# A change to a kernel

A Trainium2 kernel in Tile. Each change is traced through the code before it is run; then its result is given, and at the end why.

## The inputs

From the reference program:

~~~python
D_MODEL = 1024
BATCH = 1
SEQ = 1024
DEPTH = 1
CTX_LEN = 256
GRID_W = 64
SSM_CH_PER_GROUP = 16
SSM_GROUPS = 32
SSM_WIDTH = SSM_GROUPS * SSM_CH_PER_GROUP
SSM_STATE = 64
SSM_DT_MIN = 1e-3
SSM_DT_MAX = 1e-1
HEAD_DIM = 64
N_Q_HEADS = 8
N_KV_HEADS = 2
Q_PER_KV = N_Q_HEADS // N_KV_HEADS
ATTN_WIDTH = N_Q_HEADS * HEAD_DIM
KV_WIDTH = N_KV_HEADS * HEAD_DIM
WINDOW = 128
ATTN_BLOCK = WINDOW
ROPE_BASE = 10000.0
ROPE_PAIRS_PER_AXIS = HEAD_DIM // 4
IN_COLS = SSM_WIDTH + ATTN_WIDTH + 2 * KV_WIDTH + 2 * D_MODEL
N_EXPERTS = 32
TOP_K = 4
D_EXPERT = D_MODEL
SWIGLU_LIMIT = 7.0
SWIGLU_ALPHA = 1.702
MOE_BLOCK = 128
LN_EPS = 1e-5
DEEPNORM_ALPHA = (2 * DEPTH) ** 0.25
DEEPNORM_BETA = (8 * DEPTH) ** -0.25
NEG_INF = -1e30
kernel_name = 'hybrid_s5_swa_moe_prefix_layer'
~~~

The reference program's inputs, by name, type and shape:

~~~text
x: float32 [1, 1024, 1024]
c: float32 [1, 1024]
ctx: float32 [1, 256, 1024]
c_ctx: float32 [1024]
ln_in_g: float32 [1024]
ln_in_b: float32 [1024]
w_mod: float32 [1, 1024, 6144]
b_mod: float32 [1, 6144]
w_in: float32 [1, 1024, 3328]
ssm_lam_re: float32 [1, 2, 32, 64]
ssm_lam_im: float32 [1, 2, 32, 64]
ssm_log_step: float32 [1, 2, 32]
ssm_b_re: float32 [1, 2, 32, 64, 16]
ssm_b_im: float32 [1, 2, 32, 64, 16]
ssm_c_re: float32 [1, 2, 32, 16, 64]
ssm_c_im: float32 [1, 2, 32, 16, 64]
ssm_d: float32 [1, 32, 16]
w_glu: float32 [1, 512, 512]
b_glu: float32 [1, 512]
attn_sink: float32 [1, 8]
w_ssm_out: float32 [1, 512, 1024]
w_att_out: float32 [1, 512, 1024]
w_o: float32 [1, 1024, 1024]
ln1_g: float32 [1, 1024]
ln1_b: float32 [1, 1024]
w_router: float32 [1, 1024, 32]
b_router: float32 [1, 32]
w_gate_up: float32 [1, 32, 1024, 2048]
b_gate_up: float32 [1, 32, 2048]
w_down: float32 [1, 32, 1024, 1024]
b_down: float32 [1, 32, 1024]
ln2_g: float32 [1, 1024]
ln2_b: float32 [1, 1024]
~~~

## The kernel

This version passes the check below. Parts that the changes do not touch are left out, as marked.

~~~python
import math
from contextlib import ExitStack
import numpy as np
import concourse.bass as bass
from concourse import mybir
F32 = mybir.dt.float32
F32R = mybir.dt.float32r
BF16 = mybir.dt.bfloat16
I32 = mybir.dt.int32
U32 = mybir.dt.uint32
ACTF = mybir.ActivationFunctionType
ALU = mybir.AluOpType
# ... lines 13 to 15 left out
D = 1024
# ... lines 17 to 39 left out
def mm3(nc, out, lhs, rhs, nk, lsel, rsel, start=True, stop=True):
    lh, ll = lhs
    rh, rl = rhs
    for k in range(nk):
        last = stop and k == nk - 1
        nc.tensor.matmul(out, lhsT=lsel(lh, k), rhs=rsel(rh, k), start=start and k == 0, stop=False)
        nc.tensor.matmul(out, lhsT=lsel(lh, k), rhs=rsel(rl, k), start=False, stop=False)
        nc.tensor.matmul(out, lhsT=lsel(ll, k), rhs=rsel(rh, k), start=False, stop=last)
# ... lines 48 to 63 left out
def ln_stats(nc, pool, src, mv, tag):
    st = pool.tile([128, 2, 6], F32, tag=tag + "st", name=tag + "st")
    for j in range(2):
        nc.vector.bn_stats(st[:, j, :], src[:, j * 512:(j + 1) * 512])
    nc.vector.bn_aggr(mv, st.rearrange("p a b -> p (a b)"))
def body(tc, a, o):
    nc = tc.nc
    K = Ctx()
    es = ExitStack()
    with es:
        cst = es.enter_context(tc.tile_pool(name="cst", bufs=1))
        dram = es.enter_context(tc.tile_pool(name="dram", bufs=1, space=DRAM))
        K.ident = cst.tile([128, 128], F32, name="ident")
        nc.sync.dma_start(out=K.ident, in_=a["ident"])
        K.cols = cst.tile([128, 68], F32, name="cols")
        nc.sync.dma_start(out=K.cols, in_=a["cols"])
        K.xhat_d = dram.tile([S, D], F32, name="xhat_d")
        K.rows_d = dram.tile([4, D], F32, name="rows_d")
        K.xm_d = dram.tile([S, D], F32, name="xm_d")
        K.acc_d = dram.tile([S + 128, D], F32, name="acc_d")
        K.kv_d = dram.tile([NCTX + S, 256], F32, name="kv_d")
        K.q_d = dram.tile([S, 512], F32, name="q_d")
        K.gate_d = dram.tile([16, 128, S], F32, name="gate_d")
        K.o_d = dram.tile([4, 128, S], F32, name="o_d")
        K.ssm_d = dram.tile([8, 128, S], F32, name="ssm_d")
        K.z_d = dram.tile([S, 512], F32, name="z_d")
        K.win_d = dram.tile([4, 128, 8 * 2 * 128], F32, name="win_d")
        K.wout_d = dram.tile([4, 128, 2 * 8 * 128], F32, name="wout_d")
        K.m_d = dram.tile([4, 128, 8 * 128], F32, name="m_d")
        K.tab_d = dram.tile([64, 34], F32, name="tab_d")
        K.tabe_d = dram.tile([64, 1], I32, name="tabe_d")
        K.cst = cst
        K.mask = cst.tile([128, 8, 2, 32], BF16, name="mask")
        K.gts = cst.tile([128, 8, 32], F32, name="gts")
        K.b_cols = a["b_cols"]
# ... lines 99 to 101 left out
class Filler:
    def __init__(self):
        self.jobs = []
    def add(self, gen):
        self.jobs.append(gen)
    def emit(self, us=1e9):
        while self.jobs and us > 1.5:
            try:
                t = next(self.jobs[0])
# ... lines 111 to 113 left out
            if t is None:
# ... lines 115 to 119 left out
def pre(tc, a, K, top):
    nc = tc.nc
    es = ExitStack()
    with es:
        pool = lambda st, name, bufs=1, **k: st.enter_context(tc.tile_pool(name=name, bufs=bufs, **k))
        K.mm = pool(es, "mm", 2, space=PSUM)
        K.tp = pool(es, "tp", 2, space=PSUM)
        K.sm = pool(es, "sm", 2, side="right")
        K.wp = pool(es, "wp", 2, side="right")
        gs, ss, us, cs, ls, fs = (es.enter_context(ExitStack()) for _ in range(6))
        up = pool(us, "up", side="right")
        K.uh = up.tile([128, KT, S], F32R, name="uh")
        K.ul = up.tile([128, KT, S], F32R, name="ul")
        K.rope = up.tile([128, 8, 3, 32], F32, name="rope")
        cp = pool(cs, "cp", side="right")
        K.ch = cp.tile([128, KT, NCTX], F32R, name="ch")
        K.cl = cp.tile([128, KT, NCTX], F32R, name="cl")
        ws = opening(tc, a, K, pool, ls, fs, cs)
        K.yp = pool(ss, "yp", 3, space=PSUM)
        u5 = pool(ss, "u5")
        K.U = u5.tile([128, G, NPOS], F32, name="U")
        with ExitStack() as rs:
            rp = pool(rs, "rp", 1, side="right")
            for c in range(2):
                s_in(tc, a, K, rp, c, ws if c == 0 else load_w(tc, K, a["w_in"][:, 256:512]))
        cs.close()
        K.stg = pool(us, "stg", 2, side="right")
# ... lines 147 to 175 left out
        for _ in range(5):
            next(att)
# ... lines 178 to 180 left out
        K.tiles = 0
        K.chosen = []
        K.todo = []
        K.late = None
        K.last = False
        def tail():
            with ExitStack() as zs:
# ... lines 188 to 190 left out
                for job in (glu, ssm_out):
                    for t in job(tc, a, K, zp):
                        next(rest, None)
                        yield t
                for _ in rest:
                    pass
            yield from merge(tc, a, K, gs)
        fl.add(tail())
        for _ in att:
            pass
        xs.close()
        K.late = top.enter_context(tc.tile_pool(name="late", bufs=1))
        with ExitStack() as ws:
            rank_consts(tc, a, K, pool(ws, "rkt", side="right"))
            wo = pool(ws, "wo")
            K.ps = pool(ws, "lps", 2, space=PSUM)
            K.lp = pool(ws, "lgp", 1, space=PSUM)
            residual2_consts(tc, a, K, pool(ws, "res2"))
            K.wo = [load_w(tc, K, a["w_o"][:, c * 256:(c + 1) * 256], to=[wo.tile([128, KT, 256], F32R, name="wo%d%d" % (c, i)) for i in range(2)])
                    for c in range(2)]
            K.rk = pool(ws, "rk")
            while not K.last:
# ... lines 213 to 219 stand in the diff
def load_raw(tc, K, src, n=256, kt=KT):
    raw = K.wp.tile([128, kt, n], F32, tag="raw", name="raw")
    tc.nc.sync.dma_start(out=raw, in_=src.rearrange("(k p) n -> p k n", p=128))
    return raw
def load_w(tc, K, src, n=256, kt=KT, eng=None, to=None, raw=None):
    nc = tc.nc
    raw = load_raw(tc, K, src, n, kt) if raw is None else raw
    hi, lo = to or (K.wp.tile([128, kt, n], F32R, tag=t, name=t) for t in ("whi", "wlo"))
    split(nc, hi, lo, raw, eng)
    return hi, lo
def s_in(tc, a, K, rp, c, w):
# ... lines 231 to 233 left out
    for m in range(2):
        p = K.mm.tile([128, 512], F32, tag="mm", name="mm")
        mm3(nc, p[:, 0:256], (K.ch, K.cl), w, KT, lambda t, k: t[:, k, m * 128:(m + 1) * 128], sl)
        for s in range(4):
            nc.scalar.activation(out=rc[:, :, m * 4 + s, :], in_=p[s * 32:(s + 1) * 32, 0:256].rearrange("p (g h) -> p g h", h=16), func=ACTF.Copy)
    r = rp.tile([128, 16, T, 16], F32, tag="r", name="r")
    for s in range(T):
        p = K.mm.tile([128, 512], F32, tag="mm", name="mm")
        mm3(nc, p[:, 0:256], (K.uh, K.ul), w, KT, lambda t, k: t[:, k, s:S:T], sl)
        nc.scalar.activation(out=r[:, :, s, :], in_=p[:, 0:256].rearrange("p (g h) -> p g h", h=16), func=ACTF.Copy)
    for q in range(4):
        p = K.tp.tile([128, 512], F32, tag="tp", name="tp")
        for i in range(4):
            nc.tensor.transpose(p[:, i * 128:(i + 1) * 128], r[:, q * 4 + i].rearrange("p s h -> p (s h)"), K.ident)
        g0 = c * 16 + q * 4
        nc.vector.tensor_copy(K.U[:, g0:g0 + 4, 0:NCH], p.rearrange("p (g c) -> p g c", g=4))
    p = K.tp.tile([128, 512], F32, tag="tp", name="tp")
    for i in range(16):
        nc.tensor.transpose(p[:, i * 32:(i + 1) * 32], rc[:, i].rearrange("p s h -> p (s h)"), K.ident[0:32, 0:32])
    nc.vector.tensor_copy(K.U[:, c * 16:(c + 1) * 16, NCH:], p.rearrange("p (g c) -> p g c", g=16))
def rope(tc, K, dst, src, t, heads):
# ... lines 255 to 258 left out
    nc.vector.tensor_tensor(t1[:, 0:n].rearrange("p (a d) -> p a d", d=32), src.rearrange("p (a d) -> p a d", d=32),
                            K.rope[:, t, 0:1, :].to_broadcast([128, 2 * heads, 32]), ALU.mult)
    nc.vector.tensor_tensor(t2[:, 0:n].rearrange("p (h j d) -> p h j d", j=2, d=32),
                            src.rearrange("p (h j d) -> p h j d", j=2, d=32)[:, :, ::-1, :],
                            K.rope[:, t, 1:3, :].unsqueeze(1).to_broadcast([128, heads, 2, 32]), ALU.mult)
    nc.vector.tensor_tensor(dst, t1[:, 0:n], t2[:, 0:n], ALU.add)
def kv_rows(tc, a, K, w):
    nc = tc.nc
    sl = lambda t, k: t[:, k, :]
    for t in range(10):
        yield
        p = K.mm.tile([128, 512], F32, tag="mm", name="mm")
# ... lines 271 to 273 left out
        if t < 2:
            nc.scalar.activation(out=s, in_=p[:, 0:256], func=ACTF.Copy)
        else:
            nc.scalar.activation(out=s[:, 128:256], in_=p[:, 128:256], func=ACTF.Copy)
# ... lines 278 to 282 left out
        p = K.mm.tile([128, 512], F32, tag="mm", name="mm")
# ... lines 284 to 293 left out
            p = K.mm.tile([128, 512], F32, tag="mm", name="mm")
# ... lines 295 to 299 left out
def s5_state(tc, a, K, es):
# ... lines 301 to 303 left out
    K.XS = XS
    with ExitStack() as ws:
        wp = ws.enter_context(tc.tile_pool(name="win", bufs=2, side="right"))
        for b in range(8):
            wi = wp.tile([128, 4, 2, 128], F32, tag="wi", name="wi")
            nc.sync.dma_start(out=wi.rearrange("p g r m -> p (g r m)"), in_=K.win_d[b // 2][:, b % 2 * 1024:(b % 2 + 1) * 1024])
            for i in range(4):
# ... lines 311 to 316 left out
                nc.scalar.activation(out=xo[0:64, :, 0:NCC], in_=v[0:64, :, NCH:], func=ACTF.Copy)
                nc.scalar.activation(out=xo[0:64, :, NCC:], in_=v[0:64, :, 0:NCH], func=ACTF.Copy)
# ... lines 319 to 329 left out
def s5_read(tc, a, K, es, fl):
    nc = tc.nc
    sp = es.enter_context(tc.tile_pool(name="rd", bufs=1))
    for b in range(8):
# ... lines 334 to 339 left out
        gs = slice(b * 4, b * 4 + 4)
        for r in range(2):
            f = K.XS[0:64, NCC - 1:NPOS - 1, r, gs].rearrange("p c g -> p g c")
            w = K.XS[64:128, NPOS - 2:NCC - 2:-1, r, gs].rearrange("p c g -> p g c")
            nc.scalar.activation(out=ss[0:64, r], in_=f, func=ACTF.Copy)
# ... lines 345 to 357 left out
def glu(tc, a, K, zp):
    nc = tc.nc
    w = load_w(tc, K, a["w_glu"], 512, 4)
    for c in range(4):
# ... lines 362 to 365 left out
        for t in range(2):
            r = zp.tile([128, 512], F32, tag="zrow", bufs=2, name="zrow")
            nc.sync.dma_start(out=r, in_=K.z_d[t0 + t * 128:t0 + (t + 1) * 128, :])
            p = K.tp.tile([128, 512], F32, tag="tp", name="tp")
            for b in range(4):
                nc.tensor.transpose(p[:, b * 128:(b + 1) * 128], r[:, b * 128:(b + 1) * 128], K.ident)
            nc.scalar.activation(out=zt[:, :, t * 128:(t + 1) * 128], in_=p.rearrange("p (b n) -> p b n", b=4), func=ACTF.Copy)
# ... lines 373 to 375 left out
            p = K.mm.tile([128, 512], F32, tag="mm", name="mm")
# ... lines 377 to 394 left out
                p = K.mm.tile([128, 512], F32, tag="mm", name="mm")
# ... lines 396 to 399 left out
def attention(tc, a, K, es, fl):
# ... lines 401 to 421 left out
        p = K.tp.tile([128, 512], F32, tag="tp", name="tp")
# ... lines 423 to 441 left out
        p = K.tp.tile([128, 512], F32, tag="tp", name="tp")
# ... lines 443 to 477 left out
        P = []
        for i in range(2):
            t = pp.tile([128, 640], F32, tag="P", name="P")
# ... lines 481 to 492 left out
    def values(n, kv, P):
# ... lines 494 to 497 left out
        def transposed(j):
            p = K.tp.tile([128, 512], F32, tag="tp", name="tp")
# ... lines 500 to 502 left out
            pl = tpp.tile([128, 512], F32R, tag="pl", name="pl")
# ... lines 504 to 506 left out
        for j, kt in enumerate(kts):
            if j + 1 < len(kts):
                transposed(j + 1)
            ph, pl = parts.pop(j)
# ... lines 511 to 516 left out
        of = wp.tile([128, 2, 128], F32, tag="of", name="of")
# ... lines 518 to 525 left out
    P = scores(0, 0, 0, Q)
# ... lines 527 to 547 left out
def mod_rows(tc, a, K, es):
# ... lines 549 to 553 left out
    last = None
    def finish(acc, js):
        bm = pool.tile([1, 512], F32, tag="bm", name="bm")
        nc.sync.dma_start(out=bm, in_=a["b_mod"][:, js])
        p = K.tp.tile([128, 512], F32, tag="tp", name="tp")
# ... lines 559 to 561 left out
    for j in range(8):
        js = slice(j * 512, (j + 1) * 512)
        acc = pool.tile([128, 512], F32, tag="macc", bufs=2, name="macc")
        for k in range(KT):
            w = pool.tile([128, 512], F32, tag="mw", bufs=3, name="mw")
            nc.sync.dma_start(out=w, in_=a["w_mod"][k * 128:(k + 1) * 128, 2 * D + j * 512:2 * D + (j + 1) * 512])
            c = K.cs[:, k, 0:1]
            nc.scalar.activation(out=w if k else acc, in_=w, func=ACTF.Copy, scale=c)
# ... lines 570 to 572 left out
            if k == 7 and last:
                finish(*last)
        last = acc, js
    yield 1
    finish(*last)
def residual(tc, a, K, es):
    nc = tc.nc
    pool = es.enter_context(tc.tile_pool(name="res", bufs=2, side="right"))
    for c in range(2):
        cs = slice(c * 512, (c + 1) * 512)
        gb = pool.tile([128, 2, 512], F32, tag="gb", bufs=1, name="gb")
        nc.sync.dma_start(out=gb, in_=a["ln_rows"][2:4, cs].unsqueeze(0).to_broadcast([128, 2, 512]))
        nc.gpsimd.tensor_scalar(gb, gb, ALPHA, 1.0, ALU.mult, ALU.mult)
        for t in range(8):
            x = pool.tile([128, 512], F32, tag="x", name="x")
            d = K.xhat_d[t * 128:(t + 1) * 128, cs]
# ... lines 589 to 593 left out
def router_consts(tc, a, K, rp, hp, wr, br):
# ... lines 595 to 599 left out
    t = hp.tile([128, D], F32, tag="xm", name="x0")
    wb, ones, gb = t[:, 0:256].rearrange("p (k e) -> p k e", k=8), t[:, 256:384], t[:, 384:400].rearrange("p (j k) -> p j k", j=2)
    v.scalar_tensor_tensor(gb, m[:, 1:2].to_broadcast([128, 2, 8]), 1.0, K.cols[:, 52:68].rearrange("p (j k) -> p j k", j=2), ALU.add, ALU.mult)
# ... lines 603 to 605 left out
    v.tensor_tensor(wn, wr, gb[:, 0].unsqueeze(2).to_broadcast([128, 8, 32]), ALU.mult)
    v.tensor_tensor(wb, wr, gb[:, 1].unsqueeze(2).to_broadcast([128, 8, 32]), ALU.mult)
    p = K.tp.tile([128, 512], F32, tag="tp", name="rc")
# ... lines 609 to 614 left out
def merge(tc, a, K, es):
# ... lines 616 to 621 left out
    hp = pool("lh", 2)
    K.sm2 = pool("lsm", 2)
    bc = lambda x, n: x.unsqueeze(0).to_broadcast([128, n, D])
    rb = rp.tile([128, 3, D], F32, name="rb")
    x0 = hp.tile([128, D], F32, tag="xm", name="x0")
# ... lines 627 to 629 left out
    nc.sync.dma_start(out=x0, in_=a["ln_rows"][1:2, :].to_broadcast([128, D]))
    nc.gpsimd.tensor_tensor(x0, x0, G2, ALU.mult)
    nc.gpsimd.tensor_tensor(B2, B2, x0, ALU.add)
    x0 = hp.tile([128, D], F32, tag="xm", name="x0")
    nc.sync.dma_start(out=x0, in_=a["ln_rows"][0:1, :].to_broadcast([128, D]))
    nc.gpsimd.tensor_tensor(G2, G2, x0, ALU.mult)
    x0 = hp.tile([128, D], F32, tag="xm", name="x0")
# ... lines 637 to 641 left out
    nc.sync.dma_start(out=br, in_=a["b_router"].unsqueeze(0).to_broadcast([128, 32]))
    e32 = rp.tile([128, 32], F32, name="e32")
    nc.sync.dma_start(out=e32, in_=a["route"][:, 384:416])
    wn, ws, wb = router_consts(tc, a, K, rp, hp, wr, br)
# ... lines 646 to 649 left out
    def weights():
        while len(ready) < 2 and sources:
            ready.append(load_w(tc, K, *sources.pop(0), eng=nc.gpsimd if len(sources) % 2 else None))
        return ready.pop(0)
    def gates(g, c):
        hs = slice(g * 256, (g + 1) * 256)
# ... lines 656 to 660 left out
    def branches(g, raw, gs, mh, ml):
        oh = mp.tile([128, 4, 256], F32R, tag="oh", name="oh")
        ol = mp.tile([128, 4, 256], F32R, tag="ol", name="ol")
        for b in range(2):
            bs = slice(b * 2, b * 2 + 2)
            split(nc, oh[:, bs], ol[:, bs], raw[b])
        for c in range(4):
# ... lines 668 to 672 left out
            for i in range(2):
                n = c % 2 * 2 + i
                p = K.mm.tile([128, 512], F32, tag="mm", name="mm")[:, 0:256]
# ... lines 676 to 679 left out
                split(nc, mh[:, c * 2 + i, :], ml[:, c * 2 + i, :], u)
            yield 2.7
    def part(g, c):
        r = gp.tile([128, 2, 256], F32, tag="r", name="r")
        nc.sync.dma_start(out=r, in_=K.xhat_d[g * 256:(g + 1) * 256, c * 256:(c + 1) * 256].rearrange("(i p) n -> p i n", p=128))
        return r
    def mix(g, r, mh, ml, h, late):
        for c in range(4):
            cs = slice(c * 256, (c + 1) * 256)
            w = weights()
            rn = part(g, c + 1) if c < 3 else None
            for i in range(2):
                p = K.mm.tile([128, 512], F32, tag="mm", name="mm")[:, 0:256]
                mm3(nc, p, (mh, ml), w, KT, lambda x, k: x[:, k, i * 128:(i + 1) * 128], lambda x, k: x[:, k, :])
                u = gp.tile([128, 256], F32, tag="u", bufs=1, name="u")
                v.tensor_tensor(u, p, g1[:, cs], ALU.mult)
                v.tensor_tensor(h[i][:, cs], u, r[:, i, :], ALU.add)
            r = rn
            yield 5.5
            t = next(late, None)
            if t is not None:
                yield t
    def norm(g, h):
        mv = K.sm2.tile([128, 2, 2], F32, tag="mv1", name="mv1")
        r = K.sm2.tile([128, 2], F32, tag="r1", name="r1")
        for i in range(2):
            ln_stats(nc, K.sm2, h[i], mv[:, i], "l1")
        rsqrt(nc, K.sm2, r, mv[:, :, 1], 2, "l1")
        for i in range(2):
            t = g * 2 + i
            v.tensor_scalar(h[i], h[i], mv[:, i, 0:1], r[:, i:i + 1], ALU.subtract, ALU.mult)
            nc.sync.dma_start(out=K.xhat_d[t * 128:(t + 1) * 128, :], in_=h[i])
            x = hp.tile([128, D], F32, tag="xm", name="xm")
            v.tensor_tensor(x, h[i], G2, ALU.mult)
            nc.gpsimd.tensor_tensor(x, x, B2, ALU.add)
            nc.sync.dma_start(out=K.xm_d[t * 128:(t + 1) * 128, :], in_=x)
            h[i] = x
    def mix_tile(i, mh, ml, late):
        t = 6 + i
        h = hp.tile([128, D], F32, tag="h", name="h")
        st = K.sm2.tile([128, 4, 6], F32, tag="l3st", name="l3st")
        mv = K.sm2.tile([128, 2], F32, tag="l3m", name="l3m")
        q = K.sm2.tile([128, 1], F32, tag="l3r", name="l3r")
        n = K.sm2.tile([128, 2], F32, tag="l3n", name="l3n")
        lg = K.sm2.tile([128, 32], F32, tag="lgs", name="lgs")
# ... lines 725 to 735 stand in the diff
            nc.sync.dma_start(out=r.rearrange("p j n -> p (j n)"), in_=K.xhat_d[t * 128:(t + 1) * 128, c * 512:(c + 1) * 512])
# ... lines 737 to 757 stand in the diff
        x = hp.tile([128, D], F32, tag="xm", name="xm")
        nc.gpsimd.tensor_tensor(x, h, G2, ALU.mult)
        nc.gpsimd.tensor_tensor(x, x, B2, ALU.add)
        nc.sync.dma_start(out=K.xm_d[t * 128:(t + 1) * 128, :], in_=x)
        yield h, choose(t, lg)
    def logits(x):
        xt = hp.tile([128, 8, 128], F32, tag="xt", bufs=1, name="xt")
        for b in range(2):
            p = K.tp.tile([128, 512], F32, tag="tp", name="tp")
            for i in range(4):
                k = b * 4 + i
                nc.tensor.transpose(p[:, i * 128:(i + 1) * 128], x[:, k * 128:(k + 1) * 128], K.ident)
            nc.scalar.activation(out=xt[:, b * 4:b * 4 + 4, :], in_=p.rearrange("p (k n) -> p k n", k=4), func=ACTF.Copy)
        yield 1.0
        p = K.tp.tile([128, 512], F32, tag="tp", name="lg")
        for k in range(8):
            nc.tensor.matmul(p[:, 0:32], lhsT=xt[:, k, :], rhs=wr[:, k, :], start=k == 0, stop=k == 7)
        lg = K.sm2.tile([128, 32], F32, tag="lgs", name="lgs")
        v.tensor_tensor(lg, p[:, 0:32], br, ALU.add)
        yield lg
    def choose(t, lg):
# ... lines 779 to 786 left out
        v.max(out=mx, in_=lg)
        v.max_index(ix, mx, lg)
# ... lines 789 to 791 left out
        v.tensor_tensor(oh, e32.unsqueeze(1).to_broadcast([128, 4, 32]), xf.unsqueeze(2).to_broadcast([128, 4, 32]), ALU.is_equal)
# ... lines 793 to 795 left out
        def gates():
            v.reciprocal(su, su)
            v.tensor_scalar(ge, ge, su, None, ALU.mult)
            v.tensor_tensor(oh, oh, ge.unsqueeze(2).to_broadcast([128, 4, 32]), ALU.mult)
            v.reduce_sum(K.gts[:, t, :], over, axis=AX.X)
        return gates
    def route(g, xs):
        for i in range(2):
            it = logits(xs[i])
            yield next(it)
            lg = next(it)
            choose(g * 2 + i, lg)()
            K.chosen.append(g * 2 + i)
            yield 1.8
            while K.late and K.chosen:
                t = K.chosen.pop(0)
                rank_tile(tc, K, t)
                gate_tile(tc, K, t)
                r = residual2(tc, K, t)
                next(r)
                yield 0.5
                K.todo.append(r)
                if len(K.todo) > 1:
                    next(K.todo.pop(0))
                    yield 1.0
    late = iter(())
    for g in range(4):
        while K.tiles < 2 * g + 2 or g == 3 and not K.late:
            yield next(late, None)
        o = K.o_d[:, :, g * 256:(g + 1) * 256].rearrange("j p t -> p j t")
        raw = []
        for b in range(2):
            x = mp.tile([128, 2, 256], F32, tag="oraw%d" % b, name="oraw")
            nc.sync.dma_start(out=x, in_=o[:, b * 2:b * 2 + 2, :])
            raw.append(x)
        gs = gates(g, 0)
        r = part(g, 0) if g < 3 else None
        yield None
        mh = mp.tile([128, 8, 256], F32R, tag="mh", name="mh")
        ml = mp.tile([128, 8, 256], F32R, tag="ml", name="ml")
        yield from branches(g, raw, gs, mh, ml)
        if g == 3:
            K.wo += [weights() for _ in range(2)]
            break
        h = [hp.tile([128, D], F32, tag="h", name="h") for _ in range(2)]
        yield from mix(g, r, mh, ml, h, late)
        for t in late:
            yield t
        norm(g, h)
        late = route(g, h)
        yield None
# ... lines 847 to 871 stand in the diff
LIMIT = 7.0
SWIGLU = 1.702
TOP = float(np.float32(LIMIT / (1 + math.exp(-SWIGLU * LIMIT))))
def rank_consts(tc, a, K, tmp):
    nc = tc.nc
    v = nc.vector
    late = K.late
    K.g2 = late.tile([128, D], F32, name="g2")
# ... lines 880 to 886 stand in the diff
    K.ones = tmp.tile([128, 128], BF16, name="ones")
    K.ms = tmp.tile([128, 9, 64], BF16, name="ms")
    K.posr = late.tile([128, 8, 32], F32, name="posr")
    K.info = late.tile([128, 8, 32, 6], BF16, name="info")
    K.iota = late.tile([128, 256], BF16, name="iota")
    K.eid = late.tile([1, 32], I32, name="eid")
    K.pick = late.tile([64, 32], F32, name="pick")
    K.cnt = late.tile([64, 32], F32, name="cnt")
    K.rid = late.tile([64, 32], F32, name="rid")
    R = K.route
    v.tensor_copy(K.tri, R[:, 0:128])
    v.tensor_copy(K.idb, K.ident)
    v.memset(K.ones, 1.0)
    v.tensor_copy(K.iota, R[:, 128:384])
    v.memset(K.ms[:, 0], 0.0)
    v.tensor_copy(K.info[:, :, :, 3], R[:, 384:392].unsqueeze(2).to_broadcast([128, 8, 32]))
    v.tensor_copy(K.info[:, :, :, 4], R[:, 448:449].unsqueeze(1).to_broadcast([128, 8, 32]))
    v.memset(K.info[:, :, :, 5], 1.0)
def rank_tile(tc, K, t):
    nc = tc.nc
    v = nc.vector
    ms = K.ms
    mb = K.mask[:, t].rearrange("p j e -> p (j e)")
    v.tensor_tensor(ms[:, t + 1], ms[:, t], mb, ALU.add)
    p = K.tp.tile([128, 512], F32, tag="tp", name="pT")
    nc.tensor.matmul(p[0:64, 128:256], lhsT=mb, rhs=K.idb, start=True, stop=True)
    nc.tensor.matmul(p[0:64, 0:128], lhsT=mb, rhs=K.tri, start=True, stop=False)
    nc.tensor.matmul(p[0:64, 0:128], lhsT=ms[:, t, :], rhs=K.ones, start=False, stop=True)
    x = K.sm2.tile([64, 128], F32, tag="rkx", name="rkx")
    nc.scalar.activation(out=x[32:64], in_=p[32:64, 128:256], func=ACTF.Copy)
    v.scalar_tensor_tensor(K.pT[32:64, t, :], p[32:64, 0:128], 1.0, x[32:64], ALU.add, ALU.mult)
def gate_tile(tc, K, t):
    nc = tc.nc
    p = K.tp.tile([128, 512], F32, tag="tp", name="gT")
    nc.tensor.transpose(p[0:32, 0:128], K.gts[:, t, :], K.ident)
    nc.scalar.activation(out=K.gT[:, t, :], in_=p[0:32, 0:128], func=ACTF.Copy)
def ranks(tc, a, K):
    nc = tc.nc
    v = nc.vector
    R, ms, ones = K.route, K.ms, K.ones
    sm = K.rk
    p = K.mm.tile([128, 512], F32, tag="mm", name="cnt")
    nc.tensor.matmul(p[:, 0:32], lhsT=ones, rhs=ms[:, 8, 0:32], start=True, stop=True)
    nc.tensor.matmul(p[0:64, 32:33], lhsT=ms[:, 8, :], rhs=ones[:, 0:1], start=True, stop=True)
    key = sm.tile([64, 32], F32, name="key")
    kc = sm.tile([64, 1], F32, name="kc")
    rk = sm.tile([64, 1], F32, name="rk")
# ... lines 934 to 945 stand in the diff
    p = K.tp.tile([128, 512], F32, tag="tp", name="pr")[:, 0:256].rearrange("p (t e) -> p t e", t=8)
    for t in range(8):
        nc.tensor.matmul(p[:, t], lhsT=K.pT[32:64, t, :], rhs=K.pk[32:64], start=True, stop=True)
    v.tensor_scalar(K.eid, q[0:1, 0:32], -1.0, 31.0, ALU.mult, ALU.add)
    v.tensor_copy(K.posr, p)
# ... lines 951 to 962 stand in the diff
        if j < 2:
            nc.gpsimd.tensor_tensor(gr, gr, K.info[:, :, :, j], ALU.subtract)
def places(tc, K, pool, pos, n):
    o = pool.tile([128, 8, 256], BF16, tag="oh", bufs=1, name="oh")
    for t in range(8):
        tc.nc.vector.tensor_scalar(o[:, t, 0:n], K.iota[:, 0:n], pos(t), None, ALU.is_equal)
    return o
def slots(tc, K, pool, ps, o, info, blocks, steps=((0, 6),)):
    nc = tc.nc
    v = nc.vector
    p = ps.tile([128, 512], F32, tag="lg", name="sl")
    out = [(pool.tile([128, 2], I32, tag="ix%d" % b, name="ix"), pool.tile([128, 1], F32, tag="gt%d" % b, name="gt")) for b in range(len(blocks))]
    for c0, c1 in steps:
# ... lines 976 to 979 left out
        for (ix, gt), (b, nb) in zip(out, enumerate(blocks)):
            L = pool.tile([128, 6], F32, tag="L%d" % b, name="L")
            v.reduce_sum(L[0:nb, c0:c1], p[0:nb, b * 256:b * 256 + 48].rearrange("p (t c) -> p c t", t=8)[:, c0:c1], axis=AX.X)
            if c1 == 6:
# ... lines 984 to 986 left out
                v.tensor_tensor(f[0:nb, 1:2], f[0:nb, 0:1], f[0:nb, 1:2], ALU.subtract)
# ... lines 988 to 993 left out
class Expert:
    def __init__(self, tc, K, P, blocks, pick, lists, eid=None):
        self.tc, self.nc, self.K, self.P, self.blocks, self.lists = tc, tc.nc, K, P, blocks, lists
# ... lines 997 to 1000 left out
    def gather(self):
        nc, P, K = self.nc, self.P, self.K
        self.rows = []
        for b, nb in enumerate(self.blocks):
# ... lines 1005 to 1008 left out
            self.rows.append(x)
# ... lines 1010 to 1013 left out
        nc, P, K = self.nc, self.P, self.K
# ... lines 1015 to 1022 left out
    def turn(self, b, rows):
        nc, K = self.nc, self.K
        nb = self.blocks[b]
        p = K.tp.tile([128, 512], F32, tag="tp", name="tp")
        for i in range(4):
            nc.tensor.transpose(p[:, i * nb:(i + 1) * nb], rows[0:nb, i * 128:(i + 1) * 128], K.ident[0:nb, 0:nb])
        return p[:, 0:4 * nb].rearrange("p (k n) -> p k n", k=4)
    def put(self, X, k0, b, lo, p):
        nb = self.blocks[b]
        hi = X[:, k0:k0 + 4, b * 128:b * 128 + nb]
        self.nc.scalar.activation(out=hi, in_=p, func=ACTF.Copy)
        yield
        self.nc.vector.tensor_tensor(X[:, k0:k0 + 4, lo:lo + nb], p, hi.bitcast(F32), ALU.subtract)
    def x_parts(self):
        self.x = self.P.xt.tile([128, KT, 512], F32R, tag="x", name="x")
# ... lines 1038 to 1041 left out
    def product(self, b, ps, X, k0, w, first, last):
# ... lines 1043 to 1045 left out
        for k in range(4):
            h = X[:, k0 + k, b * 128:b * 128 + (128 if nb == 64 else nb)]
            st, en = first and k == 0, last and k == 3
            nc.tensor.matmul(ps, lhsT=h, rhs=wh[:, k], start=st, stop=False)
# ... lines 1050 to 1053 left out
        nc, K = self.nc, self.K
        if c % 2 == 0:
            self.gu = K.mm.tile([128, 512], F32, tag="mm", name="up")
# ... lines 1057 to 1061 left out
    def whole(self, p, nb, tag):
        if nb != 64:
            return p
        nc, P = self.nc, self.P
        t = P.tmp.tile([64, 512], F32, tag=tag, bufs=1, name=tag)
        nc.scalar.activation(out=t, in_=p[64:128], func=ACTF.Copy)
        nc.vector.tensor_tensor(t, p[0:64], t, ALU.add)
        return t
    def act(self, q):
        nc, P, nb = self.nc, self.P, self.n
        x = self.whole(self.gu, nb, ("hg", "hu")[q])[0:nb]
        t = P.tmp.tile([128, 512], F32, tag=("sg", "um")[q], name="t")[0:nb]
# ... lines 1074 to 1082 left out
    def up_wide(self, c, w):
        nc, K, n = self.nc, self.K, self.n
# ... lines 1085 to 1087 left out
        for i in range(2):
            p = K.mm.tile([128, 512], F32, tag="mm", name="uw").rearrange("p (q n) -> p q n", q=2)[:, :, 0:n]
            fs = slice(i * 128, (i + 1) * 128)
# ... lines 1091 to 1093 left out
            self.uw.append(p)
    def act_wide(self, c):
        nc, P, n = self.nc, self.P, self.n
        v = nc.vector
        q, j0 = c % 2, c // 2 * 2
        t = [P.tmp.tile([128, 512], F32, tag=("sg", "um")[q], name="t") for _ in range(2)]
# ... lines 1100 to 1118 left out
        for i in range(2):
            nc.scalar.activation(out=self.a[:, j0 + i, 0:n], in_=x[i], func=ACTF.Copy)
        yield
        for i in range(2):
            hi = self.a[:, j0 + i, 0:n].bitcast(F32)
            for k, m, lo in [(0, n, 256)] if n > 192 else [(0, 128, 256), (128, 64, 192)]:
                v.tensor_tensor(self.a[:, j0 + i, lo:lo + m], x[i][:, k:k + m], hi[:, k:k + m], ALU.subtract)
# ... lines 1126 to 1147 left out
    def down(self, c, k0, w):
        if k0 == 0:
            if c == 0:
                self.y = []
            self.y.append([self.K.mm.tile([128, 512], F32, tag="mm", name="dn")[0:128 if nb == 64 else nb] for nb in self.blocks])
        for b in range(len(self.blocks)):
            self.product(b, self.y[c][b], self.a, k0, w, k0 == 0, k0 == 4)
    def store(self, c):
        nc, P, K = self.nc, self.P, self.K
        if c == 0:
            self.out = [P.y.tile([128, D], F32, tag="y", name="y") for _ in self.blocks]
        cs = slice(c * 512, (c + 1) * 512)
        for b, nb in enumerate(self.blocks):
# ... lines 1161 to 1164 left out
            nc.vector.scalar_tensor_tensor(o[0:nb, cs], y[0:nb], gt[0:nb], K.g2[0:nb, cs], ALU.mult, ALU.mult)
# ... lines 1166 to 1171 left out
class Weights:
    def __init__(self, tc, a, P):
        self.tc, self.a, self.P = tc, a, P
        self.todo = []
        self.raw = []
        self.ready = []
    def add(self, eid, wide=False):
        for m, kn, k, c in WIDE if wide else CHUNKS:
            self.todo += [(eid, m, kn // 2, k + i * kn // 2, c) for i in range(2)]
    def fetch(self):
        nc = self.tc.nc
        eid, m, kn, k, c = self.todo.pop(0)
# ... lines 1184 to 1188 left out
        self.raw.append(r)
    def prepare(self):
        nc, P = self.tc.nc, self.P
        while len(self.raw) < P.ahead and self.todo:
# ... lines 1193 to 1196 left out
        hi = P.ws.tile([128, 2 * kn, n], F32R, tag="wh", name="wh")
        lo = P.ws.tile([128, 2 * kn, n], F32R, tag="wl", name="wl")
        self.ready.append((hi, lo))
        for i in range(2):
            ks = slice(i * kn, (i + 1) * kn)
            h, l, r = (x.rearrange("p k n -> p (k n)") for x in (hi[:, ks], lo[:, ks], self.raw.pop(0)))
            nc.scalar.activation(out=h, in_=r, func=ACTF.Copy)
            h = h.bitcast(F32)
            for e, n0, n1 in ((nc.vector, 0, SHARE), (nc.gpsimd, SHARE, 1024)):
                e.tensor_tensor(l[:, n0:n1], r[:, n0:n1], h[:, n0:n1], ALU.subtract)
            yield
def weave(*jobs):
    jobs = [j for j in jobs if j is not None]
    while jobs:
        for j in jobs[:]:
            if next(j, jobs) is jobs:
                jobs.remove(j)
def expert_pools(tc, a, K, es, deep):
    P = Ctx()
    pool = lambda name, bufs=1, **k: es.enter_context(tc.tile_pool(name=name, bufs=bufs, **k))
    P.ahead = 8 if deep else 4
    P.raw = pool("eraw", P.ahead)
    P.ws = pool("ews", 4)
    P.row = pool("erow", 2)
    P.xt = pool("ext", 2 if deep else 1)
    P.at = pool("eat", 1)
    P.tmp = pool("etmp", 2)
    P.y = pool("ey", 2)
    P.pk = pool("epk", 2)
    P.li = pool("eli", 4)
    return P
def residual2_consts(tc, a, K, pool):
    nc = tc.nc
    v = nc.vector
    K.ga = pool.tile([128, D], F32, name="ga")
    nc.sync.dma_start(out=K.ga, in_=a["ln_rows"][0:1].to_broadcast([128, D]))
    nc.gpsimd.tensor_scalar(K.ga, K.ga, ALPHA, 1.0, ALU.mult, ALU.mult)
    K.bd = pool.tile([128, D], F32R, name="bd")
    for c in range(2):
        cs = slice(c * 512, (c + 1) * 512)
        br = pool.tile([128, 512], F32, tag="x", bufs=4, name="br")
        for j in range(2):
            nc.sync.dma_start(out=br[j * 32:(j + 1) * 32], in_=a["b_down"][:, cs])
        nc.sync.dma_start(out=br[64:128], in_=a["ln_rows"][1:2, cs].to_broadcast([64, 512]))
        nc.gpsimd.tensor_tensor(br[0:64], br[0:64], K.g2[0:64, cs], ALU.mult)
        nc.gpsimd.tensor_scalar(br[64:128], br[64:128], ALPHA, 1.0, ALU.mult, ALU.mult)
        nc.scalar.activation(out=K.bd[:, cs], in_=br, func=ACTF.Copy)
        for j in (32, 96):
            v.tensor_tensor(K.bd[j:j + 32, cs], br[j:j + 32], K.bd[j:j + 32, cs].bitcast(F32), ALU.subtract)
# ... lines 1246 to 1249 left out
    K.gh = [pool.tile([128, 128], F32R, name="gh%d" % i) for i in range(3)]
    for g in K.gh:
        v.tensor_copy(g[64:128], z[64:128])
    K.res = pool
def residual2(tc, K, t, h=None):
    nc = tc.nc
    v = nc.vector
    gh = K.gh[t % 3]
    gl = K.res.tile([32, 128], F32R, tag="gl", bufs=3, name="gl")
    split(nc, gh[0:32], gl, K.gT[:, t, :])
    v.tensor_copy(gh[32:64], gh[0:32].bitcast(F32))
    xs = []
    for c in range(2):
        cs = slice(c * 512, (c + 1) * 512)
        if h is None:
            x = K.res.tile([128, 512], F32, tag="x", bufs=4, name="x")
            nc.sync.dma_start(out=x, in_=K.xhat_d[t * 128:(t + 1) * 128, cs])
        else:
            x = h[:, cs]
        nc.gpsimd.tensor_tensor(x, x, K.ga[:, cs], ALU.mult)
        xs.append(x)
    yield
    for c, x in enumerate(xs):
# ... lines 1273 to 1280 stand in the diff
    nc = tc.nc
    K.bgu = late.tile([64, 2 * D], F32R, name="bgu")
    K.full = late.tile([64, 256], F32, name="full")
    nc.vector.memset(K.full, 1.0)
    nc.vector.memset(K.full[:, 192:256], 0.0)
    br = K.wp.tile([128, KT, 256], F32, tag="raw", name="br").rearrange("p k n -> p (k n)")[0:64]
    for j in range(2):
        nc.sync.dma_start(out=br[j * 32:(j + 1) * 32], in_=a["b_gate_up"])
    nc.gpsimd.tensor_scalar(br[:, D:], br[:, D:], 1.0, 1.0, ALU.add, ALU.mult)
    split_stack(nc, K.bgu, br)
def moe(tc, a, K):
    nc = tc.nc
    es = ExitStack()
    with es:
        pool = lambda st, name, bufs=1, **k: st.enter_context(tc.tile_pool(name=name, bufs=bufs, **k))
        K.mm = pool(es, "emm", 5, space=PSUM)
        K.tp = pool(es, "etp", 2, space=PSUM)
        K.lg = pool(es, "elg", 1, space=PSUM)
        with ExitStack() as st:
            P = expert_pools(tc, a, K, st, True)
# ... lines 1301 to 1304 left out
            eid = P.li.tile([1, 32], I32, bufs=1, name="eid2")
# ... lines 1306 to 1309 left out
            def place(i):
                if i < len(ORDER):
                    r = ORDER[i]
                    return places(tc, K, P.li, lambda t: K.posr[:, t, r:r + 1], CAPS[r])
            def lists(i, o, *steps):
                if i < len(ORDER):
                    r = ORDER[i]
                    return slots(tc, K, P.li, K.lg, o, lambda t: K.info[:, t, r, :], BLOCKS[CAPS[r]], *steps)
            def start(i, ls):
                if i >= len(ORDER):
                    return None
                r = ORDER[i]
                e = Expert(tc, K, P, BLOCKS[CAPS[r]], K.pick[:, r:r + 1], ls, lambda: expert_id(nc, K, r))
# ... lines 1323 to 1331 stand in the diff
                weave(next(xs))
                nc.vector.tensor_copy(eid, K.eid)
                regs.clear()
                P.ahead = 8
                for x in xs:
                    weave(x)
                nxt = start(1, next(lists(1, place(1))))
                for _ in range(2):
                    weave(W.prepare())
                cur.constants()
            prev = None
            with tc.manual_schedule(engines={mybir.EngineType.PE, mybir.EngineType.DVE, mybir.EngineType.Activation}):
                for i in range(len(ORDER)):
                    xs = iter(nxt.x_parts()) if nxt else iter(())
                    for c in range(12):
                        if c == 5:
                            ls = next(lists(i + 2, oh), None) if i + 2 < len(ORDER) else None
                        x = next(xs, None) if c in (1, 3, 6, 7) else None
# ... lines 1350 to 1361 left out
def items(tc, K, sm):
# ... lines 1363 to 1371 left out
    v.tensor_tensor(x, K.cnt, cap, ALU.subtract)
# ... lines 1373 to 1380 left out
    v.tensor_tensor(off, c0, x, ALU.subtract)
# ... lines 1382 to 1386 left out
    v.tensor_scalar(off, off, j, -128.0, ALU.subtract, ALU.mult)
# ... lines 1388 to 1399 left out
def rest(tc, a, K):
    nc = tc.nc
    v = nc.vector
    with ExitStack() as es:
        sm = es.enter_context(tc.tile_pool(name="it", bufs=1))
        n = items(tc, K, sm)
        P = expert_pools(tc, a, K, es, False)
        count = nc.values_load(n[0:1, 0:1], min_val=0, max_val=64)
        with tc.For_i(0, count, 1) as i:
            row = sm.tile([128, 34], F32, tag="row", name="row")
            nc.sync.dma_start(out=row, in_=K.tab_d[bass.ds(i, 1), :].to_broadcast([128, 34]))
# ... lines 1411 to 1413 left out
            oh = row[:, 0:32].unsqueeze(1).to_broadcast([128, 8, 32])
# ... lines 1415 to 1419 left out
            v.tensor_scalar(pos, pos, row[:, 32:33], None, ALU.subtract)
# ... lines 1421 to 1430 left out
            e = Expert(tc, K, P, (128,), pk, next(slots(tc, K, P.li, K.lg, places(tc, K, P.li, lambda t: pos[:, t:t + 1], 128),
# ... lines 1432 to 1441 left out
def finish(tc, a, o, K):
    nc = tc.nc
    v = nc.vector
    with ExitStack() as es:
        cp = es.enter_context(tc.tile_pool(name="fc", bufs=1))
        hp = es.enter_context(tc.tile_pool(name="fh", bufs=8))
        sm = es.enter_context(tc.tile_pool(name="fs", bufs=2))
        gb = cp.tile([128, 2, D], F32, name="gb")
        nc.scalar.dma_start(out=gb, in_=a["ln2"].unsqueeze(0).to_broadcast([128, 2, D]))
        for g in range(4):
            mv = sm.tile([128, 2, 2], F32, tag="mv", name="mv")
# ... lines 1453 to 1455 left out
            for i in range(2):
                t = g * 2 + i
                h = hp.tile([128, D], F32, tag="h", name="h")
                nc.sync.dma_start(out=h, in_=K.acc_d[t * 128:(t + 1) * 128, :])
                ln_stats(nc, sm, h, mv[:, i], "l2")
                hs.append(h)
            rsqrt(nc, sm, r, mv[:, :, 1], 2, "l2")
            v.scalar_tensor_tensor(b, mv[:, :, 0], -1.0, r, ALU.mult, ALU.mult)
# ... lines 1464 to 1470 left out
def mod_cols(tc, a, K, xp, tmp):
# ... lines 1472 to 1474 left out
    cs = cst.tile([128, 8, 2], F32, name="cs")
    nc.scalar.activation(out=sg, in_=K.cols[:, 0:16], func=ACTF.Sigmoid)
    nc.vector.tensor_tensor(cs.rearrange("p k j -> p j k"), K.cols[:, 0:16].rearrange("p (j k) -> p j k", j=2),
                            sg.rearrange("p (j k) -> p j k", j=2), ALU.mult)
    K.cs = cs
    ws = []
    def load(n):
        if n < 8:
# ... lines 1483 to 1485 left out
            ws.append(w)
# ... lines 1487 to 1490 left out
    for j in range(4):
        p = K.mm.tile([128, 512], F32, tag="mm", name="mm")
        for h in range(2):
            w = ws.pop(0)
            for i in range(4):
                k = h * 4 + i
                nc.tensor.matmul(p[0:2, :], lhsT=cs[:, k, :], rhs=w[:, i, :], start=k == 0, stop=k == KT - 1)
# ... lines 1498 to 1507 left out
    K.A = cst.tile([128, 8, 2], F32, name="A")
    K.B = cst.tile([128, 8, 2], F32, name="B")
# ... lines 1510 to 1516 left out
def ln_rows(tc, a, K, xs, src, t0, n):
    nc = tc.nc
    mv = K.sm.tile([128, 4, 2], F32, tag="mv", name="mv")
# ... lines 1520 to 1535 left out
        p = K.tp.tile([128, 512], F32, tag="tp", name="tp")
# ... lines 1537 to 1551 left out
def opening(tc, a, K, pool, ls, fs, cs):
# ... lines 1553 to 1555 left out
    K.s5ps = pool(fs, "s5ps", space=PSUM)
    xp = pool(ls, "xp", side="right")
    hp = pool(ls, "hp", side="right")
    tmp = pool(ls, "lntmp", 2, side="right")
# ... lines 1560 to 1590 left out
    ws = load_raw(tc, K, a["w_in"][:, 0:256])
# ... lines 1592 to 1602 left out
    K.stg = pool(cs, "kst", 2, side="right")
    ws = load_w(tc, K, None, raw=ws)
# ... lines 1605 to 1614 left out
def cmul(nc, eng, pool, outr, outi, ar, ai, br, bi, shape, tag, bufs=None):
# ... lines 1616 to 1654 left out
def s5_consts(tc, a, K, sp):
# ... lines 1656 to 1666 left out
    lr, li = lam[:, 0, :], lam[:, 1, :]
# ... lines 1668 to 1724 left out
    K.a8 = K.cst.tile([128, 2, 2, 32], F32, name="a8")
# ... lines 1726 to 1738 left out
    on = sp.tile([128, 8, 32], F32, name="on")
    v.tensor_scalar(on, op[:, 1], -1.0, None, ALU.mult)
    K.s5 = (bb, b4, bc, ip, op, on, dm)
# ... lines 1742 to 1744 left out
    bb, b4, bc, ip, op, on, dm = K.s5
# ... lines 1746 to 1798 left out
            p = K.tp.tile([128, 512], F32, tag="tp", name="tp")
# ... lines 1800 to 1873 left out
~~~

## The check

Each version is built for the chip and then run in the instruction-level simulator with its race detector on. The run must end, and the outputs must be finite and agree with the reference within bounds. A version can fail by a data race, a semaphore race, a deadlock, NaN or inf, wrong values, a read of memory that it has not written, or a refusal by the build. The simulator fills memory that was never written with NaN and refuses most reads of bytes that still belong to an earlier tile. Tile gives a tile its slot at its first write; tiles of one tag take their slots in the order in which the code first writes them, while other ready work may be reordered; a deadlock over slots is found when the kernel is built.

## Change 1, to the kernel above

~~~diff
--- before.py
+++ after.py
@@ -213,7 +213,6 @@
                 fl.emit()
             with tc.manual_schedule(engines={mybir.EngineType.DVE}):
                 fl.drain()
-                rank_gates(tc, K)
                 for r in K.todo:
                     next(r)
         expert_consts(tc, a, K, pool(top, "ec"))
@@ -725,11 +724,11 @@
         ht = hp.tile([128, 8, 128], F32, tag="xt", bufs=1, name="xt")
         pl = K.lp.tile([128, 512], F32, tag="lp", name="lp")[:, 0:32]
         def part(c):
-            p = K.tp.tile([128, 512], F32, tag="tp", name="tp")
-            for k in range(4):
-                nc.tensor.transpose(p[:, k * 128:(k + 1) * 128], h[:, (c * 4 + k) * 128:(c * 4 + k + 1) * 128], K.ident)
-            nc.scalar.activation(out=ht[:, c * 4:c * 4 + 4, :], in_=p.rearrange("p (k n) -> p k n", k=4), func=ACTF.Copy)
-            for k in range(c * 4, c * 4 + 4):
+            p = K.tp.tile([128, 512], F32, tag="tp", name="tp")[:, 0:256]
+            for k in range(2):
+                nc.tensor.transpose(p[:, k * 128:(k + 1) * 128], h[:, (c * 2 + k) * 128:(c * 2 + k + 1) * 128], K.ident)
+            nc.scalar.activation(out=ht[:, c * 2:c * 2 + 2, :], in_=p.rearrange("p (k n) -> p k n", k=2), func=ACTF.Copy)
+            for k in range(c * 2, c * 2 + 2):
                 nc.tensor.matmul(pl, lhsT=ht[:, k, :], rhs=wn[:, k, :], start=k == 0, stop=k == 7)
         for c in range(2):
             r = gp.tile([128, 2, 256], F32, tag="r", name="r")
@@ -737,21 +736,20 @@
             p = K.mm.tile([128, 512], F32, tag="mm", name="mm").rearrange("p (j n) -> p j n", j=2)
             for j in range(2):
                 mm3(nc, p[:, j], (mh, ml), K.wo[c * 2 + j], KT, lambda x, k: x[:, k, i * 128:(i + 1) * 128], lambda x, k: x[:, k, :])
-            if c:
-                part(0)
             for j in range(2):
-                cs = slice(c * 512 + j * 256, c * 512 + j * 256 + 256)
+                m = c * 2 + j
+                cs = slice(m * 256, m * 256 + 256)
                 v.tensor_tensor(h[:, cs], p[:, j], g1[:, cs], ALU.mult)
                 v.tensor_tensor(h[:, cs], h[:, cs], r[:, j], ALU.add)
-                v.bn_stats(st[:, c * 2 + j, :], h[:, cs])
+                v.bn_stats(st[:, m, :], h[:, cs])
+                part(m)
             yield 5.5
             if c == 0:
                 yield from late
-        part(1)
         v.bn_aggr(mv, st.rearrange("p a b -> p (a b)"))
-        v.scalar_tensor_tensor(lg, ws, mv[:, 0:1], pl, ALU.mult, ALU.subtract)
         rsqrt(nc, K.sm2, q, mv[:, 1:2], 1, "l3")
         v.tensor_scalar(n[:, 0:1], q, -1.0, None, ALU.mult)
+        v.scalar_tensor_tensor(lg, ws, mv[:, 0:1], pl, ALU.mult, ALU.subtract)
         v.scalar_tensor_tensor(lg, lg, n[:, 0:1], wb, ALU.mult, ALU.add)
         v.tensor_tensor(n[:, 1:2], n[:, 0:1], mv[:, 0:1], ALU.mult)
         nc.scalar.activation(out=h, in_=h, func=ACTF.Identity, scale=q, bias=n[:, 1:2])
@@ -847,25 +845,26 @@
         yield None
     K.last = True
     yield None
-    for i in range(2):
-        t = 6 + i
-        for r in mix_tile(i, mh, ml, late):
-            pass
-        late = iter(())
-        h, last = r
-        for j in K.chosen:
-            rank_tile(tc, K, j)
-            gate_tile(tc, K, j)
-            K.todo.append(residual2(tc, K, j))
-            next(K.todo[-1])
-        K.chosen.clear()
-        rank_tile(tc, K, t)
-        if i:
-            ranks(tc, a, K)
-        last()
+    def gates_of(t, last, h=None):
+        if last:
+            last()
         gate_tile(tc, K, t)
         K.todo.append(residual2(tc, K, t, h))
         next(K.todo[-1])
+    for x in mix_tile(0, mh, ml, late):
+        pass
+    it = mix_tile(1, mh, ml, ())
+    next(it)
+    for t in K.chosen:
+        rank_tile(tc, K, t)
+        gates_of(t, None)
+    rank_tile(tc, K, 6)
+    gates_of(6, x[1], x[0])
+    for x in it:
+        pass
+    rank_tile(tc, K, 7)
+    ranks(tc, a, K)
+    gates_of(7, x[1], x[0])
 CAPS = [256] * 3 + [240, 224, 208] + [192] * 9 + [128] * 14 + [64] * 3
 BLOCKS = {256: (128, 128), 240: (128, 112), 224: (128, 96), 208: (128, 80), 192: (128, 64), 128: (128,), 64: (64,)}
 ORDER = [r for i in range(16) for r in (i, 31 - i)]
@@ -880,7 +879,7 @@
     nc.sync.dma_start(out=K.g2, in_=K.rows_d[3:4, :].to_broadcast([128, D]))
     K.route = late.tile([128, 456], F32, name="route")
     nc.sync.dma_start(out=K.route, in_=a["route"])
-    K.gT = tmp.tile([32, 8, 128], F32, name="gT")
+    K.gT = late.tile([32, 8, 128], F32, name="gT")
     K.pT = tmp.tile([64, 8, 128], F32R, name="pT")
     K.tri = tmp.tile([128, 128], BF16, name="tri")
     K.idb = tmp.tile([128, 128], BF16, name="idb")
@@ -934,12 +933,12 @@
     eb = sm.tile([32, 2, 64], F32R, name="eb")
     v.scalar_tensor_tensor(key, p[0:64, 0:32], 32.0, R[0:64, 416:448], ALU.mult, ALU.add)
     v.scalar_tensor_tensor(kc, p[0:64, 32:33], 32.0, R[0:64, 449:450], ALU.mult, ALU.add)
+    v.tensor_copy(eb[:, 1], p[0:32, 32:33].to_broadcast([32, 64]))
     v.tensor_scalar(key, key, kc, None, ALU.is_gt)
+    v.tensor_copy(eb[:, 0], R[0:32, 449:450].to_broadcast([32, 64]))
     v.reduce_sum(rk, key, axis=AX.X)
     K.pk = sm.tile([64, 32], F32R, name="pk")
     v.tensor_scalar(K.pk, R[0:64, 384:416], rk, None, ALU.is_equal)
-    v.tensor_copy(eb[:, 0], R[0:32, 449:450].to_broadcast([32, 64]))
-    v.tensor_copy(eb[:, 1], p[0:32, 32:33].to_broadcast([32, 64]))
     q = K.mm.tile([128, 512], F32, tag="mm", name="er")
     for j in range(2):
         nc.tensor.matmul(q[0:64, j * 32:(j + 1) * 32], lhsT=eb[:, j], rhs=K.pk[0:32], start=True, stop=True)
@@ -951,12 +950,12 @@
     v.tensor_copy(K.pick, K.pk.bitcast(F32))
     nc.scalar.activation(out=K.rid, in_=q[0:64, 0:32], func=ACTF.Copy)
     nc.scalar.activation(out=K.cnt, in_=q[0:64, 32:64], func=ACTF.Copy)
-def rank_gates(tc, K):
+def rank_gates(tc, K, pool):
     nc = tc.nc
     p = K.tp.tile([128, 512], F32, tag="tp", name="gr")[:, 0:256].rearrange("p (t e) -> p t e", t=8)
     for t in range(8):
         nc.tensor.matmul(p[:, t], lhsT=K.gT[:, t, :], rhs=K.pick[0:32], start=True, stop=True)
-    gr = K.rk.tile([128, 8, 32], F32, name="gr")
+    gr = pool.tile([128, 8, 32], F32, bufs=1, name="gr")
     nc.scalar.activation(out=gr, in_=p, func=ACTF.Copy)
     for j in range(3):
         nc.scalar.activation(out=K.info[:, :, :, j], in_=gr, func=ACTF.Copy)
@@ -1273,8 +1272,12 @@
         cs = slice(c * 512, (c + 1) * 512)
         p = K.ps.tile([128, 512], F32, tag="pb", name="pb")
         nc.tensor.matmul(p, lhsT=gh, rhs=K.bd[:, cs], start=True, stop=False)
-        nc.tensor.matmul(p, lhsT=gl, rhs=K.bd[0:32, cs], start=False, stop=True)
-        v.tensor_tensor(x, p, x, ALU.add)
+        nc.tensor.matmul(p, lhsT=gl, rhs=K.bd[0:32, cs], start=False, stop=h is None)
+        if h is None:
+            v.tensor_tensor(x, p, x, ALU.add)
+        else:
+            nc.tensor.matmul(p, lhsT=K.ident, rhs=x, start=False, stop=True)
+            nc.scalar.activation(out=x, in_=p, func=ACTF.Copy)
         nc.sync.dma_start(out=K.acc_d[t * 128:(t + 1) * 128, cs], in_=x)
     yield
 def expert_consts(tc, a, K, late):
@@ -1323,9 +1326,10 @@
                 e.gather()
                 return e
             P.ahead = 4
-            with tc.manual_schedule(engines={mybir.EngineType.DVE}):
+            with tc.manual_schedule(engines={mybir.EngineType.DVE, mybir.EngineType.PE}):
                 it = lists(0, place(0), ((3, 6), (0, 3)))
                 cur = start(0, next(it))
+                rank_gates(tc, K, P.li)
                 weave(W.prepare())
                 next(it)
                 xs = cur.x_parts()
~~~

### Trace

1. The diff in order.
 - `rank_gates` leaves the drain block.
 - `mix_tile`'s `part` goes from two calls to four. It uses half of a `tp` bank, fills `ht` (pool `hp`, tag "xt", bufs=1) and accumulates in `pl` (bank `lp`). It is now called in both trips of the `c` loop. The `lg` read of `pl` moves behind `rsqrt`.
 - The end of `merge` becomes two generators plus `gates_of`.
 - `K.gT` moves from `tmp` to `late`.
 - The `eb` copies move up inside `ranks`.
 - `rank_gates` takes a pool, and `gr` gets bufs=1 there.
 - `residual2` with `h` adds `x` through an identity matmul and copies back on ScalarE.
 - `moe` calls `rank_gates` after the first list and adds PE to a manual schedule.

2. `part`, indices. Calls m = 0, 1, 2, 3 cover k = 0-1, 2-3, 4-5, 6-7. `start=k == 0` fires in call 0 and `stop=k == 7` in call 3. `pl` has its own bank through `K.lp` (bufs 1), so no other group's start flag clears its bits. Each call takes a fresh `tp` tile and reads `h[:, m*256:(m+1)*256]`, which the two lines above it wrote. The numbers agree.

3. `ht`, lifetime. The first write used to come in the trip c=1, after `yield from late`. Now trip c=0 runs `part(0)` and `part(1)`, which write `ht[:, 0:4]`; then comes `if c == 0: yield from late`; then trip c=1 writes `ht[:, 4:8]`. Question: does anything in `late` take the same slot? `late` is `route(2, h)`, which calls `logits`, whose first line is `xt = hp.tile([128, 8, 128], F32, tag="xt", bufs=1, name="xt")`. Pool and tag match, and there is one slot. An `xt` first written inside `late` comes after `ht` in the tag's order, so it waits until the last access of `ht`, the matmuls of `part(3)`.

4. That wait closes a cycle if, for one, an engine held in code order puts the last use of `ht` behind it. `K.last = True` is followed by `yield None`, after which `while not K.last` ends and `fl.drain()` runs under `tc.manual_schedule(engines={mybir.EngineType.DVE})`. `mix_tile` is therefore traced with VectorE in code order. (The body that handles `t is None` is left out; the drain block is printed.) The chain:
 - VectorE reaches `v.tensor_tensor(lg, p[:, 0:32], br, ALU.add)` of `logits`. This needs `p`, whose matmuls need `xt`, written by `nc.scalar.activation(out=xt...)`.
 - That write needs the slot of `ht`, released after `part(3)`.
 - `part(2)` and `part(3)` transpose `h[:, 512:1024]`, written by `v.tensor_tensor(h[:, cs], p[:, j], g1[:, cs], ALU.mult)` of c=1.
 - That instruction comes behind the `lg` add in VectorE order. The cycle is closed.

5. Question: is `late` already used up on arrival? Trip g=3 begins with `while K.tiles < 2 * g + 2 or g == 3 and not K.late: yield next(late, None)`, which could drain it during attention. The passing code helps here. If `route` had always run before `K.late` existed, `K.chosen` would hold tiles 0 to 5 at the end. The old loop would then have started six `residual2` generators before any second step. `gh = K.gh[t % 3]` has three buffers: t=3 would overwrite the `gh` of t=0 before its matmul in `for r in K.todo: next(r)`. With 6 and 7 using buffers 0 and 1, only t=5 can safely still have its second step open. So tiles 0 to 4 are popped in `while K.late and K.chosen`, with `K.late` set.

6. Where can that happen? One place is `route(1)` inside `mix` or `for t in late` of g=2, after attention. Then `K.tiles` is 8 and `K.late` is set at g=3, the waiting loop makes no trip, and `route(2)` reaches `mix_tile` untouched. The other is `route(2)` itself inside `mix_tile`. Either way `late` is not empty.

7. Sub-cases of where `route(2)` stands:
 - Untouched, or suspended after the choice for i=0: a later `logits` writes a new `xt` after `ht`, and step 4 holds.
 - Suspended inside `logits` of i=0 at `yield 1.0`: `ht` waits for that `xt`, whose matmuls need nothing later on VectorE; but the `xt` of i=1 then comes third and step 4 holds.
 - Past `yield 1.0` of i=1: no new `xt` remains and no cycle forms. This needs attention to end in a narrow window; the emit budgets are left out.

8. End of `merge`. `x` is the last value of `mix_tile(0)`, that is `(h, gates)`; `next(it)` is not assigned, so `gates_of(6, x[1], x[0])` takes tile 6. `for x in it` ends on tile 7's tuple. `rank_tile(6)` reads `K.mask[:, 6]` after `choose(6, lg)`, and `ms[:, 7]` exists before `rank_tile(7)`. Tile 7's own `part(0)` finds `ht` of tile 6 finished. This hunk keeps its data order.

9. `ranks`: `eb[:, 1]` reads `p[0:32, 32:33]` after both count matmuls, and both halves precede the `q` matmuls. Nothing is read early.

10. `residual2`: `K.ident` [128,128] and `x` [128,512] are both F32 in SBUF; the output is one bank, `start=False`, on columns that the first matmul covered. ScalarE then overwrites `x` after the matmul read it, which Tile orders. The GpSimd multiply touches SBUF only. The last stop sits on the third matmul.

11. `rank_gates` in `moe`: columns 3 to 5 of `K.info` serve the first list step; columns 0 to 2 are written by `rank_gates` before `next(it)` reads them. `K.gT` must survive `ws`, and `late` comes from `top`, so it does. `K.pick` is in `late`. The moved `gT` costs 4 KiB and `gr` 1 KiB during `moe`; pool shapes there are partly left out, so the total cannot be formed. It stays a lesser risk of refusal.

12. Weighing. Steps 3 to 7 give a slot cycle that the build would find: a single "xt" slot held by a half-filled `ht` while VectorE, in code order, waits on a second `xt`. It is avoided only if `route(2)` is already past its last `logits` write. Space is the second doubt. The forecast is that the build ends in a deadlock.

Verdict before the run: it deadlocks (chance of passing: 14 in 100).

### Result

The version deadlocked.

~~~text
DeadlockException: Deadlock detected!
Tile x_10719 (needed by I-10720, InstDMACopy from kernel.py::1265) is waiting for a slot of tag 'x' (without tag= or offset=, a tile's tag is its name) of pool 'res2' (bufs=4); all of that tag's slots are held by x_10272, x_10275, x_10645, x_10648.
Tile r_10940 (needed by I-10941, InstDMACopy from kernel.py::735) is waiting for a slot of tag 'r' (without tag= or offset=, a tile's tag is its name) of pool 'ggate' (bufs=2); all of that tag's slots are held by r_10735, r_10850.
Tile xt_10587 (needed by I-10593, InstActivation from kernel.py::768) is waiting for a slot of tag 'xt' (without tag= or offset=, a tile's tag is its name) of pool 'lh' (bufs=1); all of that tag's slots are held by xt_10516.
Tile mm_10942 (needed by I-10943, InstMatmult from kernel.py::45) is waiting for a slot of tag 'mm' (without tag= or offset=, a tile's tag is its name) of pool 'mm' (bufs=2); all of that tag's slots are held by mm_10737, mm_10852.
If the tiles on a line above must be live at the same time, raise bufs= for their tag or give some of them another tag.
  line 1874, in kernel: with tile.TileContext(nc) as tc:
~~~

## Trying a fix

Steps 3, 4 and 7 found this fault. `xt_10587`, written at line 768 in `logits`, needs the one "xt" slot of pool `lh`, held by `xt_10516`, which is `ht`, half filled before `yield from late`. The lines for `x_10719`, `r_10940` and `mm_10942` likely follow from the stopped VectorE queue.

~~~diff
--- before.py
+++ after.py
@@ -743,8 +743,11 @@
                 v.tensor_tensor(h[:, cs], h[:, cs], r[:, j], ALU.add)
                 v.bn_stats(st[:, m, :], h[:, cs])
-                part(m)
+                if c:
+                    part(m)
             yield 5.5
             if c == 0:
                 yield from late
+                part(0)
+                part(1)
         v.bn_aggr(mv, st.rearrange("p a b -> p (a b)"))
         rsqrt(nc, K.sm2, q, mv[:, 1:2], 1, "l3")
~~~

Every `xt` of `late` now precedes the first write of `ht` and is released without it; `part` still runs four times, in the order 0 to 3, so the `pl` flags hold. No buffer is added. Tile 7 runs its first two parts after the gates of tile 6, with `pl` already read. The remaining risk is a fault that the deadlock hid: the PE code order in `moe`. That outweighs the risk of the patch itself. Chance of passing: 77 in 100.

The patched version passed the check.

The pass confirms the slot cycle and shows that nothing it hid stops this check; the patched version was not run on a chip. The patch cures the fault for the check and keeps the four quarter calls. It gives up tracing the first two parts beside the `h` writes of trip c=0, for tile 7 too, where `late` is empty and no new `xt` threatens. The other hunks were not tested alone.

## Why change 1 failed

The rule that decides the case is the stated one: a tile takes its slot at its first write, and tiles of one tag are first written in the order in which the code writes them. Before the change `part(0)` stood under `if c:`, so `ht`, although its `hp.tile(...)` line was just as early, was first written after `yield from late`.

On a chip. The build stops while the instructions are being ordered, so no program exists and nothing reaches a chip.

The trace in hindsight. Steps 3 and 4 decided it, and both hold. Step 4 and the sub-cases of step 7 lean on left-out lines, the `None` branch of `emit` and the emit budgets; the waiting `xt` shows that `late` still had a `logits` write to make, so the narrow escape of step 7 did not occur. The doubt of step 11 is settled: the patched version keeps the 4 KiB `gT` and the 1 KiB `gr` and builds. It also keeps the identity matmul of step 10, the reordering of step 9 and the two generators of step 8, with the first two parts of tile 7 now traced after `gates_of(6, x[1], x[0])`.

To carry over. When a change moves a tile's first write ahead of other code, such as a `yield from`, check whether that code first writes tiles of the same tag, so that together they need more slots than the tag has. If so, check whether the tile's last use must wait for that code's work, for instance through the data, through the order in which another tag's tiles are first written, or through an engine held in code order.
